# A change to a kernel

A Trainium2 kernel in raw Bass. Each change is traced through the code before it is run; then its result is given, and at the end why.

## The inputs

From the reference program:

~~~python
D_MODEL = 1024
BATCH = 1
SEQ = 256
DEPTH = 2
N_MIXERS = 2
D_FF = 4 * D_MODEL
RMS_EPS = 1e-6
NEG_INF = -1e30
GDN_HEADS = D_MODEL // 128
GDN_DK = 128
GDN_DV = 128
GDN_CONV = 5
GDN_CHUNK = 64
GDN_QKV = GDN_HEADS * (2 * GDN_DK + GDN_DV)
GDN_IN = GDN_QKV + GDN_HEADS * GDN_DV + 4 * GDN_HEADS
DSWA_CONFIGS = ((128, 1), (512, 4), (2048, 16))
DSWA_HEADS_PER_GROUP = 6
DSWA_HEAD_DIM = 64
DSWA_HEADS = len(DSWA_CONFIGS) * DSWA_HEADS_PER_GROUP
DSWA_WIDTH = DSWA_HEADS * DSWA_HEAD_DIM
REL_BUCKETS = 32
REL_MAX_DIST = 1024
N_LAYERS_A = (DEPTH + 1) // 2
N_LAYERS_B = DEPTH // 2
N_HEADS_MLA = 8
QK_NOPE = 64
QK_ROPE = 32
V_HEAD = 64
Q_RANK = 384
KV_RANK = 256
ROPE_THETA = 10000.0
Q_BLOCK = 128
MLA_WIDTH = N_HEADS_MLA * V_HEAD
POOL_WINDOWS = (2, 4, 8, 16)
POOL_GROUPS = 4
POOL_GROUP = 128
POOL_WIDTH = POOL_GROUPS * POOL_GROUP
POOL_OUT_GROUP = D_MODEL // POOL_GROUPS
CONV_HEADS = 8
CONV_HEAD_DIM = 64
CONV_WIDTH = CONV_HEADS * CONV_HEAD_DIM
CONV_K = 3
def setup_inputs(seed=0):
    out = dict(first_inputs(seed))
    for name, value in second_inputs(seed + 1).items():
        if name != "x":
            out[name + "_2"] = value
    return out
def setup_inputs(seed=0):
    import zlib
    import numpy as np
    out = dict(_drawn_inputs(seed))
    spreads = {}
    factors = {'rel_bias': 5.699,
     'gdn_norm_w': 3.651,
     'b_mod_2': 3.316,
     'b_gate_2': 8.0,
     'q_norm_g_2': 8.0,
     'w_uq_2': 2.718,
     'kv_norm_g_2': 8.0,
     'pool_scale_2': 5.067,
     'norm2_g_2': 3.663}
    for name, (base, spread) in spreads.items():
        noise = np.random.default_rng([zlib.crc32(name.encode()), seed]).standard_normal(out[name].shape)
        drawn = base * np.exp(spread * noise) if base else spread * noise
        out[name] = __import__('jax').numpy.asarray(drawn.astype(out[name].dtype))
    for name, factor in factors.items():
        out[name] = (out[name] * factor).astype(out[name].dtype)
    return out
~~~

## The kernel

This version passes the check below. Parts that the changes do not touch are left out, as marked.

~~~python
from contextlib import ExitStack
import math
import numpy as np
import concourse.bass as bass
from concourse import mybir
ALU = mybir.AluOpType
ACT = mybir.ActivationFunctionType
F32 = mybir.dt.float32
I32 = mybir.dt.int32
U32 = mybir.dt.uint32
U8 = mybir.dt.uint8
AX = mybir.AxisListType.X
P = 128
D = 1024
KC = D // P
T = 256
TT = T // P
# ... lines 18 to 23 stand in the diff
TZW = 3 * P
NL = 2
MH, NOPE, ROPE, VH, QR, KVR = 8, 64, 32, 64, 384, 256
DQK = NOPE + ROPE
QKW = QR + KVR
NE, CAP, FF = 16, 32, 1024
C_PU, C_CX, C_CB, C_CC, C_GL = 672, 1184, 1696, 2208, 2720
NEG = -1e30
# ... lines 32 to 38 left out
for _n, _rows in enumerate(ROWS):
# ... lines 40 to 55 left out
def rel_buckets():
    rel = np.arange(-(T - 1), T)
    nb = BUCKETS // 2
    me = nb // 2
    n = np.abs(rel)
    nf = np.maximum(n, 1).astype(np.float32)
    large = me + (np.log(nf / np.float32(me)) / np.float32(math.log(MAX_DIST / me)) * np.float32(nb - me)).astype(np.int32)
    large = np.minimum(large, nb - 1)
    return np.where(rel > 0, nb, 0) + np.where(n < me, n, large)
NREL = 2 * T - 1
def constants():
    i = np.arange(P)
    eye = np.eye(P, dtype=np.float32)
    ones = np.ones((P, P), np.float32)
    cum = np.stack([(i[:, None] <= i[None]), (i[:, None] >= i[None])], 1).astype(np.float32)
    neg = np.where(cum > 0, 0.0, NEG).astype(np.float32)
# ... lines 72 to 84 stand in the diff
        lo, hi = np.clip(t - w // 2, 0, T - 1), np.clip(t + w // 2 - 1, 0, T - 1)
        inside = (t[None] >= lo[:, None]) & (t[None] <= hi[:, None])
        pm[g] = inside / (hi - lo + 1).astype(np.float32)[:, None] - np.eye(T, dtype=np.float32)
    pool = pm.transpose(2, 0, 1).reshape(TT, P, 4, T).transpose(1, 0, 2, 3)
    rel = np.arange(-(T - 1), T)
    onehot = (rel_buckets()[None] == np.arange(BUCKETS)[:, None]).astype(np.float32)
    mask = np.zeros((SH, NREL), np.float32)
    for g, d in enumerate(SDIL):
# ... lines 93 to 99 stand in the diff
def program(nc, A, out, stop=None):
    with ExitStack() as ctx:
        sb = lambda n, s, d=F32: ctx.enter_context(nc.sbuf_tensor(n, s, d))
        sems = {}
        def sem(n):
            if n not in sems:
                sems[n] = ctx.enter_context(nc.semaphore(n))
            return sems[n]
        PS = ctx.enter_context(nc.psum_tensor("psum", [P, 8, 512], F32))
        ring = sb("ring", [P, RING, SLOT])
        X = sb("x_resid", [P, TT, D])
        XN = sb("x_normed", [P, TT, D])
        HT = sb("h_featmajor", [P, KC, T])
        base = sb("base", [P, 2 * P + 18])
        COLS = sb("param_cols", [P, 4 * P])
        MODC = sb("mod_cols", [P, NL, 48])
        CACT = sb("c_act", [P, KC])
# ... lines 117 to 123 stand in the diff
        class Carve:
            def __init__(self, at=0):
                self.at = at
            def __call__(self, *shape, parts=P):
                n = int(np.prod(shape))
                v = ar[0:parts, self.at:self.at + n]
# ... lines 130 to 138 left out
        def bank(b, n=512):
            return PS[:, b, 0:n]
        def pair(b, w):
            return PS[:, b, :].rearrange("p (a w) -> p a w", w=w)
        c = Carve()
        KQT = c(GH, 2, T)
        KN = c(GH, TT, P)
        V = c(GH, TT, P)
# ... lines 147 to 152 stand in the diff
        GC = c(2, 2, 8)
        EG = c(2, 2, 8)
        KD_S = c(2, 2, 8)
        TOT = c(2, 2, 8)
        RQK = c(TT, 16)
        RQV = c(TT, 16)
# ... lines 159 to 163 left out
        OA = Carve(top)
        O_ACC = OA(TT, GH, P)
        GJ = OA.at
        lanes = []
        for _ in range(2):
            lanes.append(dict(DT=OA(4, P), KD=OA(4, 2, P), Tm=OA(4, P), U=OA(4, P)))
        SST = OA(4, P)
        VN = OA(4, P)
        R1 = OA(4, P)
# ... lines 173 to 240 left out
        zero1 = sb("zero", [P, 1])[:]
        GCOL = sb("gate_cols", [P, 16])[:]
        SCL = sb("norm_scale", [P, KC])[:]
        BIA = sb("norm_shift", [P, KC])[:]
        LC = sb("layer_cols", [P, 49])[:]
        PSC, BG, CW, QKG = LC[:, 0:8], LC[:, 8:32], LC[:, 32:44], LC[:, 44:49]
        IDXU = sb("topk_index", [16, CAP], U32)
# ... lines 248 to 257 stand in the diff
            eng.wait_ge(w_full[n % RING], (turns + (n // RING + 1)) * 16)
        def colof(name, i):
            return COLS[:, COL[name] + i:COL[name] + i + 1]
        block = ctx.enter_context(nc.Block())
        FGR2 = GR
        @block.sync
        def _(sp):
            def load(n, src, turns=0, parts=P):
                if n >= RING:
                    sp.wait_ge(w_free[n % RING], turns + n // RING)
                a, b = src.shape[1], src.shape[2]
                dst = ring[0:parts, n % RING, 0:a * b].rearrange("p (a b) -> p a b", b=b)
                sp.dma_start(dst, src).then_inc(w_full[n % RING], 16)
            def dump(n):
                sp.wait_ge(sem("x_ready"), n)
                sp.dma_start(out[0].rearrange("(t p) d -> p t d", p=P), X[:]).then_inc(sem("out_stored"), 16)
                sp.wait_ge(sem("out_stored"), 16)
            def cols(w, a, b):
                return w.rearrange("(k p) n -> p k n", p=P)[:, :, a:b]
            sp.dma_start(base[:], A["k_base"]).then_inc(sem("params_in"), 16)
            for n, group in enumerate(ROWS):
                at = 0
                for name, cnt in group:
                    v = A[name]
                    nd = len(v.shape)
                    flat = v.rearrange({1: "a -> a", 2: "a b -> (a b)", 3: "a b c -> (a b c)", 4: "a b c d -> (a b c d)"}[nd])
                    sp.dma_start(XN[at:at + cnt, 1, n * P:(n + 1) * P],
                                 flat.rearrange("(r w) -> r w", w=P)).then_inc(sem("params_in"), 16)
                    at += cnt
            sp.dma_start(X[:], A["x"][0].rearrange("(t p) d -> p t d", p=P)).then_inc(sem("x_in"), 16)
# ... lines 288 to 293 stand in the diff
            sp.dma_start(ALOG, A["gdn_a_log"].rearrange("a b c -> a (b c)").partition_broadcast(P)[:, 0]).then_inc(sem("gdn_in"), 16)
            for t in range(TT):
                sp.dma_start(POSI[:, t:t + 1], A["positions_2"][0, t * P:(t + 1) * P].rearrange("(p a) -> p a", a=1)).then_inc(sem("gdn_in"), 16)
            for u in range(1, 8):
                load(U_QKV + u, cols(A["gdn_w_in"][0], 512 * u, 512 * (u + 1)))
            load(U_AB, cols(A["gdn_w_in"][0], 4096, 4128))
            def halves(w, u):
                return w[u * 512:(u + 1) * 512, :].rearrange("(k p) n -> p k n", p=P)
            for u in range(2):
                load(U_GOUT + u, halves(A["gdn_w_out"][0], u))
            if stop == "gdn":
                return dump(1)
            def mlp(l):
                w1, w2, wm = A["mlp_w1"][l], A["mlp_w2"][l], A["w_mod_2"][l]
# ... lines 308 to 314 left out
                with sp.Fori(0, 2) as i:
# ... lines 316 to 326 left out
            sp.wait_ge(sem("x_ready"), 2)
            sp.dma_start(ROH[0:BUCKETS, 0:NREL], A["k_onehot"]).then_inc(sem("tables_in"), 16)
            sp.dma_start(RMK[0:SH, 0:NREL], A["k_winmask"]).then_inc(sem("tables_in"), 16)
            sp.dma_start(RTB[0:BUCKETS, :], A["rel_bias"]).then_inc(sem("tables_in"), 16)
            sp.dma_start(RJ, A["k_reverse"]).then_inc(sem("tables_in"), 16)
            sp.dma_start(FGR, A["norm_final"].rearrange("(a d) -> a d", a=1).partition_broadcast(P)[:, 0]).then_inc(sem("fgr_in"), 16)
            w = A["dswa_w_in"][0]
            for u in range(7):
                load(U_SIN + u, cols(w, 512 * u, min(512 * (u + 1), 3456)))
            sp.wait_ge(sem("rel_vec"), 1)
            sp.dma_start(rel_dram, RV[0:SH, 0:NREL]).then_inc(sem("rel_out"), 16)
            sp.wait_ge(sem("rel_out"), 16)
            tz = lambda h: bass.AP(rel_dram.tensor, rel_dram.offset + h * NREL, [[1, P], [1, TZW]])
            for h in range(SH):
                if h >= 2:
                    sp.wait_ge(sem("s_biased"), 2 * (h - 1))
                sp.dma_start(TZ[:, h % 2, :], tz(h)).then_inc(sem(f"tz_in{h % 2}"), 16)
            wo = A["dswa_w_out"][0]
# ... lines 345 to 350 left out
            sp.wait_ge(sem("x_ready"), 5)
            sp.dma_start(POOLM.rearrange("p a b c -> p (a b c)"), A["k_pool"]).then_inc(sem("tables_in"), 16)
            with sp.Fori(0, NL) as L:
# ... lines 354 to 356 left out
                sp.wait_ge(sem("x_ready"), L * 2 + 5)
                sp.dma_start(WPOOL, one(A["w_pool_2"]).rearrange("g c n -> c g n")).then_inc(sem("side_in"), 16)
                sp.dma_start(WR, one(A["w_router_2"]).rearrange("(k p) n -> p k n", p=P)).then_inc(sem("side_in"), 16)
                wi = one(A["w_in_2"])
# ... lines 361 to 363 left out
                ld(V_UQ, one(A["w_uq_2"]).rearrange("(k p) n -> p k n", p=P))
                ld(V_UKV, one(A["w_ukv_2"]).rearrange("(k p) n -> p k n", p=P))
                ld(V_OA, one(A["w_oa_2"]).rearrange("(k p) n -> p k n", p=P))
                for g in range(6):
                    if g == 4:
                        ld(V_OC, one(A["w_oc_2"]).rearrange("(k p) n -> p k n", p=P))
                    ld(V_GL[g], cols(wi, C_GL + 512 * g, C_GL + 512 * (g + 1)))
                for u in range(2):
                    ld(V_OUT + u, halves(one(A["w_out_2"]), u))
                with sp.Fori(0, NE) as e:
                    two = lambda ap: one(ap)[bass.ds(e, 1)][0]
                    for m, name in enumerate(("w_gate_2", "w_up_2")):
                        for u in range(2):
                            load(U_SEC + V_MOE + 2 * m + u, halves(two(A[name]), u), tu + e)
                    for u in range(2):
                        load(U_SEC + V_MOE + 4 + u, cols(two(A["w_down_2"]), 512 * u, 512 * (u + 1)), tu + e)
            sp.wait_ge(sem("x_ready"), 9)
            sp.dma_start(FGR2, A["final_g_2"].rearrange("(a d) -> a d", a=1).partition_broadcast(P)[:, 0]).then_inc(sem("fgr_in"), 16)
            for t in range(TT):
                sp.wait_ge(sem("x_ready"), t + 1 + 9)
                sp.dma_start(out[0, t * P:(t + 1) * P, :], X[:, t, :]).then_inc(sem("out_stored"), 16)
            sp.wait_ge(sem("out_stored"), 16 * TT)
# ... lines 386 to 396 left out
        def _(pe):
# ... lines 398 to 400 left out
            def norm(k):
                pe.wait_ge(sem("xn0"), k + 1)
                for t in range(TT):
                    if t == 1:
                        pe.wait_ge(sem("xn1"), k + 1)
                    for dc in range(KC):
                        o = pair(4 + dc // 2, P)[:, (dc % 2) * 2 + t]
                        ins = nc.tensor.transpose(o, XN[:, t, dc * P:(dc + 1) * P], ident)
# ... lines 409 to 412 left out
            for n, group in enumerate(ROWS):
                cnt = sum(x for _, x in group)
                ins = nc.tensor.transpose(PS[:, 3, n * P:n * P + cnt], XN[0:cnt, 1, n * P:(n + 1) * P], ident[0:cnt, 0:cnt])
# ... lines 416 to 431 left out
            def turn(ch):
# ... lines 433 to 438 left out
                src = KQT[:, ch, 1, :] if ch < GH else KQT[:, ch - GH, 0, :] if ch < 2 * GH else CV[:, ch % 3, :]
                for t in range(TT):
                    ins = nc.tensor.transpose(PS[:, 4 + ch % 2, t * P:(t + 1) * P], src[:, t * P:(t + 1) * P], ident)
# ... lines 442 to 460 left out
            for t in range(TT):
                for k in range(KC):
                    ins = mm(PS[:, 6, t * 32:(t + 1) * 32], HT[:, k, t * P:(t + 1) * P],
# ... lines 464 to 466 left out
            for g in range(4):
                if g >= 2:
                    pe.wait_ge(sem("knt_done"), g - 1)
                for hh in range(2):
                    for t in range(TT):
                        ins = nc.tensor.transpose(pair(4 + g % 2, P)[:, hh * 2 + t], KN[:, 2 * g + hh, t, :], ident)
                ins.then_inc(sem("knt_mm"), 1)
            pe.wait_ge(sem("gs_ready"), 1)
            for d in range(2):
                rhs = GS[:, :, d * 8:(d + 1) * 8]
                mm(PS[:, 7, d * 16:(d + 1) * 16].rearrange("p (a b) -> p a b", b=8), CUM[:, d, :], rhs, start=True, stop=True)
                ins = mm(PS[:, 7, 32 + d * 16:48 + d * 16].rearrange("p (a b) -> p a b", b=8), ones, rhs, start=True, stop=True)
# ... lines 479 to 482 left out
            nlev = len(LEVELS)
            for it in range(4):
                d, hg = it // 2, (it % 2) * 4
                fst, snd = (0, 1) if d == 0 else (1, 0)
                if it >= 1:
                    pe.wait_ge(sem("core_done"), it)
# ... lines 489 to 528 stand in the diff
                    ins = mm(pair(6, P)[:, h], lanes[fst]["U"][:, h], R1[:, h], start=True, stop=True)
                ins.then_inc(sem("vn_mm"), 1)
                pe.wait_ge(sem("vn_out"), 2 * it + 1)
                pe.wait_ge(sem("kdec"), it + 1)
                for h in range(4):
                    ins = mm(pair(7, P)[:, h], lanes[fst]["Tm"][:, h], VN[:, h], start=True, stop=True)
                ins.then_inc(sem("s_mm"), 1)
                for h in range(4):
                    ins = mm(pair(2, P)[:, h], lanes[fst]["KD"][:, h, 1], VN[:, h], start=True, stop=True)
                ins.then_inc(sem("o_mm"), 1)
                pe.wait_ge(sem("s_out"), it + 1)
                for h in range(4):
                    mm(pair(0, P)[:, h], KQT[:, hg + h, 0, snd * P:(snd + 1) * P], SST[:, h], start=True, stop=True)
                    ins = mm(pair(1, P)[:, h], KQT[:, hg + h, 1, snd * P:(snd + 1) * P], SST[:, h], start=True, stop=True)
                ins.then_inc(sem("ks_mm"), 1)
                pe.wait_ge(sem("r1_ready"), 2 * it + 2)
                for h in range(4):
                    ins = mm(pair(6, P)[:, h], lanes[snd]["U"][:, h], R1[:, h], start=True, stop=True)
                ins.then_inc(sem("vn_mm"), 1)
                pe.wait_ge(sem("vn_out"), 2 * it + 2)
                for h in range(4):
                    ins = mm(pair(7, P)[:, h], lanes[snd]["KD"][:, h, 1], VN[:, h], start=True, stop=True)
                ins.then_inc(sem("o_mm"), 1)
            for t in range(TT):
                pe.wait_ge(sem("y_ready"), t + 1)
                for dc in range(KC):
                    ins = nc.tensor.transpose(pair(3 + dc // 2, P)[:, (dc % 2) * 2 + t], XN[:, t, dc * P:(dc + 1) * P], ident)
# ... lines 556 to 570 left out
            def mlp(l):
# ... lines 572 to 582 left out
                def chunk(u, n_up, n_down, turns, mods, first=False, last=False):
# ... lines 584 to 587 left out
                    for t in range(TT):
                        for cc in range(4):
                            ins = nc.tensor.transpose(pair(6 + cc // 2, P)[:, (cc % 2) * 2 + t], RL[:, t, cc * P:(cc + 1) * P], ident)
# ... lines 591 to 598 left out
                with pe.Fori(0, 2) as i:
                    for j in range(3):
# ... lines 601 to 604 left out
                        for cc in range(8):
                            ins = mm(PS[:, 6, cc:cc + 1], MA[cc // 4][:, (cc % 4) * P:(cc % 4 + 1) * P], ones[:, 0:1],
# ... lines 607 to 617 left out
            mm(PS[0:SH, 3, 0:NREL], RTB[0:BUCKETS, :], ROH[0:BUCKETS, 0:NREL], start=True, stop=True).then_inc(sem("rel_mm"), 1)
# ... lines 619 to 633 left out
            for i, (n, a, w, tot, b) in enumerate(((4, 256, 256, 512, 4), (5, 0, 512, 512, 6), (6, 0, 384, 384, 4))):
# ... lines 635 to 688 left out
            with pe.Fori(0, NL) as L:
# ... lines 690 to 834 left out
                for t in range(TT):
                    for k in range(KC):
                        ins = mm(PS[:, 4, t * NE:(t + 1) * NE], HT[:, k, t * P:(t + 1) * P], WR[:, k, :], start=k == 0, stop=k == KC - 1)
                ins.then_inc(sem("router_mm"), 1)
                pe.wait_ge(sem("aff_ready"), L + 1)
                for t in range(TT):
                    ins = nc.tensor.transpose(PS[0:NE, 5, t * P:(t + 1) * P], AFF[:, t, :], ident)
# ... lines 842 to 847 left out
                for dc in range(KC):
                    if dc >= 4:
                        pe.wait_ge(sem(f"xg_out{dc % 2}"), L * 4 + (dc - 4) // 2 + 1)
                    for t in range(TT):
                        ins = mm(bank(dc % 4), XN[:, t, dc * P:(dc + 1) * P], ST[:, t, :], start=t == 0, stop=t == 1)
# ... lines 853 to 856 left out
                for b in range(4):
                    mm(bank(b), zero1.to_broadcast([P, P]), zero1.to_broadcast([P, 512]), start=True, stop=False, skip_group_check=True)
                with pe.Fori(0, NE) as e:
# ... lines 860 to 864 left out
                    for m in range(2):
                        if m == 1:
                            pe.wait_ge(sem("he_ready"), ev + 1)
                        for u in range(2):
                            full(pe, v + 2 * m + u, te)
                            for kk in range(4):
                                for j in range(4):
                                    ins = mm(PS[32 * j:32 * j + 32, 4 + m, 0:T], XGE[:, 4 * u + kk, :],
                                             W(v + 2 * m + u, D)[:, kk, j * T:(j + 1) * T],
                                             start=u == 0 and kk == 0, stop=u == 1 and kk == 3, tile_position=(0, 32 * j),
# ... lines 875 to 877 left out
                    for t in range(TT):
                        ins = nc.tensor.transpose(PS[:, 6, T + t * P:T + (t + 1) * P], SREP[:, t].rearrange("p a b -> p (a b)"), ident)
# ... lines 880 to 882 left out
                    for cc in range(2):
                        ins = nc.tensor.transpose(PS[:, 6, cc * P:(cc + 1) * P], HE[:, cc * P:(cc + 1) * P], ident)
                    ins.then_inc(sem("hte_mm"), 1)
                    pe.wait_ge(sem("hte_out"), ev + 1)
                    for u in range(2):
                        full(pe, v + 4 + u, te)
                        yb = (7, 4)[u]
                        for cc in range(2):
                            for j in range(4):
                                ins = mm(PS[32 * j:32 * j + 32, yb, :], HTE[:, cc, 32 * j:32 * j + 32], W(v + 4 + u, 512)[:, 2 * j + cc, :],
                                         start=cc == 0, stop=cc == 1, tile_position=(0, 32 * j), skip_group_check=True)
# ... lines 894 to 901 left out
        def _(dve):
            v = nc.vector
            settle = v.drain
            def bc(ap, n):
                return ap.unsqueeze(2).to_broadcast([ap.shape[0], ap.shape[1], n])
            def bm(ap, n):
                return ap.unsqueeze(1).to_broadcast([ap.shape[0], n, ap.shape[1]])
            def mean_square(r):
                v.tensor_tensor_reduce(out=XN[:, 1, :], in0=X[:, 1, :], in1=X[:, 1, :], scale=1.0, scalar=0.0,
# ... lines 911 to 915 left out
            def norm(r, j, scale, shift=None):
                mean_square(r)
                v.tensor_scalar(XN[:, 1, :], X[:, 1, :], rstd[:, 1:2], None, ALU.mult).then_inc(sem("xn1"), 1)
# ... lines 919 to 950 left out
            def to_tokens(ch):
                dve.wait_ge(sem("turned"), ch + 1)
                dst = KN[:, ch - GH] if ch < 2 * GH else V[:, ch - 2 * GH]
                v.tensor_copy(dst, pair(4 + ch % 2, P)[:, 0:2]).then_inc(sem("tok_done"), 1)
            for ch in range(24):
                conv(ch)
                if ch - 3 >= GH:
# ... lines 958 to 964 stand in the diff
            s2 = [SPT[:, i, :].rearrange("p (t c) -> p t c", c=16) for i in range(6)]
            v.tensor_tensor(s2[0], ab[:, :, 0:16], bm(DTB, 2), ALU.add)
            settle()
            v.scalar_tensor_tensor(s2[1], s2[0], -1.0, s2[0], ALU.mult, ALU.min).then_inc(sem("decay_in"), 1)
            dve.wait_ge(sem("sq_done"), 16)
            v.tensor_scalar(RQK, RQK, 1e-6, None, ALU.add).then_inc(sem("gdn_ms"), 1)
            dve.wait_ge(sem("gdn_rs"), 1)
            for t in range(TT):
                ins = v.tensor_tensor(KN[:, :, t, :], KN[:, :, t, :], bc(RQV[:, t, 8:16], P), ALU.mult)
# ... lines 974 to 978 left out
            v.reciprocal(BT, s2[4])
            v.scalar_tensor_tensor(GS, s2[5], -1.0, bm(ALOG, 2), ALU.mult, ALU.mult)
            settle()
            v.tensor_copy(TOT[:, 0, 0, 0:1], GS[:, 0, 0:1]).then_inc(sem("gs_ready"), 1)
            for u in range(2):
                for t in range(TT):
                    dve.wait_ge(sem("z_act"), 2 * u + t + 1)
                    z = Z[:, t, u * 512:(u + 1) * 512].rearrange("p (a b) -> p a b", b=P)
                    v.tensor_tensor(z, z, bm(NW, 4), ALU.mult).then_inc(sem("tok_out"), 1)
            dve.wait_ge(sem("cum_mm"), 1)
            flat = lambda a: a.rearrange("p a b c -> p (a b c)")
            v.tensor_copy(flat(GC), PS[:, 7, 0:32])
# ... lines 991 to 997 stand in the diff
                hs = slice(hg, hg + 4)
# ... lines 999 to 1026 stand in the diff
                if d == 0:
                    v.tensor_copy(o, pair(2, P))
                else:
                    v.tensor_tensor(o, pair(2, P), o, ALU.add)
                dve.wait_ge(sem("ks_mm"), it + 1)
                eg = bc(EG[:, d, snd, hs], P)
                v.tensor_tensor(R1, pair(0, P), eg, ALU.mult)
                settle()
                v.tensor_tensor(R1, V[:, hs, snd, :], R1, ALU.subtract)
                settle()
                v.tensor_tensor(R1, R1, bc(BT[:, snd, d * 8 + hg:d * 8 + hg + 4], P), ALU.mult).then_inc(sem("r1_ready"), 1)
                qs = lanes[snd]["Tm"]
                v.tensor_tensor(qs, pair(1, P), eg, ALU.mult)
                settle()
                dve.wait_ge(sem("o_mm"), 2 * it + 2)
                o = O_ACC[:, snd, hs]
                if d == 0:
                    v.tensor_tensor(o, pair(7, P), qs, ALU.add).then_inc(sem("core_done"), 1)
                else:
                    v.tensor_tensor(qs, pair(7, P), qs, ALU.add)
                    settle()
                    v.tensor_tensor(o, o, qs, ALU.add).then_inc(sem("core_done"), 1)
# ... lines 1049 to 1064 left out
            for t in range(TT):
                y = XN[:, t, :].rearrange("p (h e) -> p h e", e=P)
                v.tensor_tensor(y, O_ACC[:, t], bc(fac[:, t * 8:(t + 1) * 8], P), ALU.mult)
                settle()
                v.tensor_tensor(XN[:, t, :], XN[:, t, :], Z[:, t, :], ALU.mult).then_inc(sem("y_ready"), 1)
# ... lines 1070 to 1076 left out
            def mlp(l):
                n0 = U_MLP[l]
                with dve.Fori(0, 2) as i:
                    for j in range(3):
# ... lines 1081 to 1095 left out
                        v.tensor_tensor(MODC[:, l, bass.ds(m * 8, 8)], PS[:, 6, 0:8],
# ... lines 1097 to 1108 left out
            v.tensor_tensor(RV[0:SH, 0:NREL], PS[0:SH, 3, 0:NREL], RMK[0:SH, 0:NREL], ALU.add).then_inc(sem("rel_vec"), 1)
            for i, (n, w, at, b) in enumerate(((4, 256, 0, 4), (5, 512, 256, 6), (6, 384, 768, 4))):
# ... lines 1111 to 1136 left out
            for g in range(3):
                js = slice(g * SGRP, (g + 1) * SGRP)
# ... lines 1139 to 1147 left out
            for g in range(3):
                js = slice(g * SGRP, (g + 1) * SGRP)
                v.tensor_tensor(SC[:, :, js], SC[:, :, js], DEN, ALU.mult)
            settle()
            for t in range(TT):
                o = SO[:, t, :].rearrange("p (h e) -> p h e", e=SE)
                v.tensor_tensor(o, o, bc(SC[:, t, :], SE), ALU.mult).then_inc(sem("y_ready"), 1)
# ... lines 1155 to 1224 left out
            with dve.Fori(0, NL) as L:
# ... lines 1226 to 1337 left out
                v.tensor_reduce(RM, PS[:, 4, 0:TT * NE].rearrange("p (t e) -> p t e", e=NE), AX, ALU.max, negate=True).then_inc(sem("rm"), 1)
# ... lines 1339 to 1345 left out
                v.tensor_copy(AT[0:NE, :], PS[0:NE, 5, 0:T])
# ... lines 1347 to 1358 left out
                eye16 = ident[0:NE, 0:NE].unsqueeze(2).to_broadcast([NE, NE, CAP])
                for j, src in enumerate((IDXF, VALS)):
                    ins = v.tensor_tensor(BD[0:NE, j, :].rearrange("p (e s) -> p e s", s=CAP), bm(src[0:NE, :], NE), eye16, ALU.mult)
# ... lines 1362 to 1374 left out
                with dve.Fori(0, NE) as e:
# ... lines 1376 to 1382 left out
                    for t in range(TT):
                        ins = v.tensor_copy(SREP[:, t], STV[:, t, bass.ds(e * CAP, CAP)].unsqueeze(1).to_broadcast([P, 4, CAP]))
# ... lines 1385 to 1399 left out
        def _(act):
            a = nc.scalar
            settle = a.drain
            def mean_square(r, x_count):
                if x_count is not None:
                    act.wait_ge(sem("x_ready"), x_count)
                a.activation(XN[:, 0, :], X[:, 0, :], ACT.Square, accum_out=ssq[:, 0:1])
                settle()
                a.copy(ajunk[:], ssq[:, 0:1]).then_inc(sem("ssq_act"), 1)
            def norm(r, j, x_count, scale, shift=None):
                mean_square(r, x_count)
                act.wait_ge(sem("rstd_ready"), r + 1)
                a.activation(XN[:, 0, :], X[:, 0, :], ACT.Copy, scale=rstd[:, 0:1]).then_inc(sem("xn0"), 1)
# ... lines 1413 to 1418 left out
            for n, group in enumerate(ROWS):
                cnt = sum(x for _, x in group)
                a.copy(COLS[:, n * P:n * P + cnt], PS[:, 3, n * P:n * P + cnt]).then_inc(sem("cols_ready"), 1)
# ... lines 1422 to 1425 left out
            def conv_in(ch):
# ... lines 1427 to 1429 left out
                a.copy(CP[:, ch % 3, 2:2 + T], bank(ch % 4, T)).then_inc(sem("chunk_out"), 1)
            def silu(ch):
                act.wait_ge(sem("conv_out"), ch + 1)
                dst = KQT[:, ch, 1, :] if ch < GH else KQT[:, ch - GH, 0, :] if ch < 2 * GH else CV[:, ch % 3, :]
                a.activation(dst, CV[:, ch % 3, :], ACT.Silu).then_inc(sem("silu"), 1)
            def squares(ch):
# ... lines 1436 to 1443 left out
                a.copy(ajunk[:], RQK[:, 1, ch:ch + 1]).then_inc(sem("sq_done"), 1)
# ... lines 1445 to 1450 left out
            silu(23)
            for u in range(2):
                for t in range(TT):
                    if t == 0:
                        act.wait_ge(sem("tok_mm"), u + 1)
                    else:
# ... lines 1457 to 1463 stand in the diff
            a.activation(ALOG, ALOG, ACT.Exp)
            settle()
            a.activation(s2[3], s2[2], ACT.Ln, bias=1.0).then_inc(sem("decay_out"), 1)
            for g in range(4):
                act.wait_ge(sem("knt_mm"), g + 1)
                a.copy(KQT[:, 2 * g:2 * g + 2, 0, :], pair(4 + g % 2, T)).then_inc(sem("knt_done"), 1)
            act.wait_ge(sem("decay_in"), 1 + 1)
            a.activation(EG, GC, ACT.Exp)
            a.activation(KD_S, KD_S, ACT.Exp).then_inc(sem("decay_out"), 1)
            for it in range(4):
# ... lines 1474 to 1488 stand in the diff
                        act.wait_ge(sem("o_mm"), 2 * it + 1)
                    a.copy(VN, pair(6, P)).then_inc(sem("vn_out"), 1)
                    if i == 0:
                        act.wait_ge(sem("s_mm"), it + 1)
                        a.copy(SST, pair(7, P)).then_inc(sem("s_out"), 1)
            act.wait_ge(sem("y_turned"), 1)
            for i in (0, 1):
                a.copy(HT[:, 2 * i:2 * i + 2, :], pair(3 + i, T)).then_inc(sem("y_back"), 1)
# ... lines 1497 to 1529 left out
            for ch in range(18):
# ... lines 1531 to 1538 left out
                else:
                    ins = a.copy(SQKT[:, ch, :], src)
                ins.then_inc(sem("chunk_out"), 1)
            for h in range(SH + 1):
# ... lines 1543 to 1547 left out
                if h >= 1:
                    g = h - 1
                    act.wait_ge(sem("p_turned"), g + 1)
                    a.copy(SPT2[:, g % 2], pair(2 + g % 2, T)).then_inc(sem("pt_out"), 1)
# ... lines 1552 to 1554 left out
            for i in (0, 2, 4):
                w = 2 if i < 4 else 1
                a.copy(SOT[:, 2 * i:2 * i + w, :], pair(i, T)[:, 0:w]).then_inc(sem("y_back"), 1)
# ... lines 1558 to 1565 left out
            with act.Fori(0, NL) as L:
# ... lines 1567 to 1569 left out
                for i, (b, w, name, n) in enumerate(((0, QR, "cq_mm", V_CQ), (2, KVR, "kv_mm", V_KV))):
# ... lines 1571 to 1574 left out
                a.copy(ajunk[:], SS2[:, 3:4]).then_inc(sem("sq2"), 1)
                for t in range(TT):
# ... lines 1577 to 1580 left out
                    ins = a.copy(PU[:, t, :], bank(4 + t))
                ins.then_inc(sem("pu_out"), 1)
                spent(act, u2 + V_CX, tu)
                for b in range(2):
                    ins = a.copy(CX[:, 2 * b:2 * b + 2, :], pair(6 + b, T))
# ... lines 1586 to 1589 left out
                for j in range(2):
                    act.wait_ge(sem("mix_mm"), L * 2 + j + 1)
                    a.copy(MIXT[:, 2 * j:2 * j + 2, :], pair(7, T)).then_inc(sem("mix_out"), 1)
# ... lines 1593 to 1597 left out
                for b in range(4):
                    t, h = b // 2, b % 2
                    act.wait_ge(sem("mk_ready"), L * 4 + b + 1)
                    ins = a.copy(MV[:, t, 4 * h:4 * h + 4, :], pair(b, P)[:, :, NOPE:P])
                ins.then_inc(sem("mv_out"), 1)
                for g in range(0, 8, 2):
# ... lines 1604 to 1606 left out
                    a.copy(dst[0:DQK, 2 * gg:2 * gg + 2, :], pair(b, T)[0:DQK]).then_inc(sem("mqk_out"), 1)
                for h in range(MH + 1):
# ... lines 1609 to 1615 left out
                    if h >= 1:
                        g = h - 1
                        act.wait_ge(sem("p_turned"), L * 8 + g + 1 + SH)
                        a.copy(MPT[g % 2], pair(2 + g % 2, T)).then_inc(sem("pt_out"), 1)
                act.wait_ge(sem("m_pv"), L * 2 + 1)
                a.copy(OT[:, 0:2, :], pair(4, T)).then_inc(sem("ot_out"), 1)
# ... lines 1622 to 1630 left out
                a.copy(GR, PS[:, 4:6, :].rearrange("p a b -> p (a b)")).then_inc(sem("gr_out"), 1)
                norm(L * 2 + 6, L * 2 + 5, L * 2 + 6, lambda dc: SCL[:, dc:dc + 1], lambda dc: BIA[:, dc:dc + 1])
                act.wait_ge(sem("rm"), L + 1)
                for t in range(TT):
                    a.activation(AFF[:, t, :], PS[:, 4, t * NE:(t + 1) * NE], ACT.Exp, bias=RM[:, t:t + 1], accum_out=RSM[:, t:t + 1])
                    settle()
                a.copy(ajunk[:], RSM[:, 1:2]).then_inc(sem("aff_exp"), 1)
# ... lines 1638 to 1640 left out
                with act.Fori(0, NE) as e:
# ... lines 1642 to 1649 left out
                    a.copy(S4, PS[:, 6, T:2 * T]).then_inc(sem("s4_out"), 1)
                    act.wait_ge(sem("hte_mm"), ev + 1)
                    a.copy(HTE, pair(6, P)[:, 0:2]).then_inc(sem("hte_out"), 1)
                act.wait_ge(sem("spread"), L * 2 + 2)
                a.copy(GR, PS[:, 6:8, :].rearrange("p a b -> p (a b)")).then_inc(sem("gr_out"), 1)
            mean_square(9, 9)
        @block.gpsimd
        def _(pool):
# ... lines 1658 to 1664 left out
            g.drain()
            def rsqrt(out, x, n):
                return g.tensor_tensor(out, x, nhalf[:, 0:n], ALU.pow)
            def norm(r):
                pool.wait_ge(sem("var_ready"), r + 1)
                rsqrt(rstd[:], var[:], 2).then_inc(sem("rstd_ready"), 1)
# ... lines 1671 to 1676 stand in the diff
                return
            norm(1)
            if stop == "mlp0":
                return
            norm(2)
            norm(3)
# ... lines 1683 to 1695 left out
def kernel(**inputs):
# ... lines 1697 to 1700 left out
    for name, a in [(n, np.ascontiguousarray(inputs[n])) for n in NAMES] + list(constants().items()):
# ... lines 1702 to 1707 left out
~~~

## The check

Each version is built for the chip and then run in the instruction-level simulator with its race detector on. The run must end, and the outputs must be finite and agree with the reference within bounds. A version can fail by a data race, a semaphore race, a deadlock, NaN or inf, wrong values, a read of memory that it has not written, or a refusal by the build. The simulator fills memory that was never written with NaN and refuses most reads of bytes that still belong to an earlier tile.

## Change 1, to the kernel above

~~~diff
--- before.py
+++ after.py
@@ -18,6 +18,9 @@
 EPS = 1e-6
 GH = 8
 LEVELS = (2, 4, 8, 16, 32, 64)
+Q32 = 32
+NSMALL = 4
+NMASK = 2 * 7 * P + 2 * (NSMALL + 1) * Q32
 SH, SE, SGRP, SHALF = 18, 64, 6, 64
 SDIL = (1, 4, 16)
 BUCKETS, MAX_DIST = 32, 1024
@@ -72,13 +75,14 @@
     fr = (10000.0 ** (-np.arange(0, ROPE, 2, dtype=np.float32) / np.float32(ROPE))).astype(np.float32)
     tok = np.stack([i, i + P], 1).astype(np.float32)
     fconst = np.concatenate([eye, ones, np.tile(fr[None], (P, 1)), tok], 1)
-    gconst = np.concatenate([cum.reshape(P, -1), neg.reshape(P, -1)], 1)
+    gconst = np.concatenate([cum.reshape(P, -1), neg.reshape(P, -1), np.tile(eye[:Q32, :Q32], (P // Q32, 1))], 1)
     low = []
     for s in (1,) + LEVELS:
         same = (i[:, None] // (2 * s)) == (i[None] // (2 * s))
         low.append(same & (i[:, None] % (2 * s) >= s) & (i[None] % (2 * s) < s))
     low = np.stack(low, 1)
     masks = np.stack([low, low.transpose(2, 1, 0)], 1).astype(np.float32)
+    small = np.stack([np.tile(masks[:Q32, :, s, :Q32], (P // Q32, 1, 1)) for s in range(NSMALL + 1)], 2)
     t = np.arange(T)
     pm = np.zeros((4, T, T), np.float32)
     for g, w in enumerate((2, 4, 8, 16)):
@@ -93,7 +97,7 @@
         bad = (rel % d != 0) | (np.abs(rel) > SHALF * d)
         mask[g * SGRP:(g + 1) * SGRP, bad] = NEG
     return {
-        "k_base": fconst, "k_gdn": gconst, "k_masks": np.ascontiguousarray(masks.reshape(P, -1)),
+        "k_base": fconst, "k_gdn": gconst, "k_masks": np.concatenate([masks.reshape(P, -1), small.reshape(P, -1)], 1),
         "k_pool": np.ascontiguousarray(pool.reshape(P, -1)).astype(np.float32),
         "k_onehot": onehot, "k_reverse": np.ascontiguousarray(eye[::-1]), "k_winmask": mask,
     }
@@ -117,7 +121,7 @@
         ssq = sb("ssq", [P, 2]); var = sb("var", [P, 2]); rstd = sb("rstd", [P, 2])
         nhalf = sb("neg_half", [P, 64])
         ar = sb("arena", [P, 20480])
-        marks = sb("block_masks", [P, 2 * 7 * P], U8)
+        marks = sb("block_masks", [P, NMASK], U8)
         rel_dram = nc.dram_tensor("rel_scratch", [SH, NREL], F32, kind="Internal").ap()
         ident, ones = base[:, 0:P], base[:, P:2 * P]
         freq, tokid = base[:, 2 * P:2 * P + 16], base[:, 2 * P + 16:2 * P + 18]
@@ -147,6 +151,7 @@
         Z = c(TT, D)
         CUM = c(2, P)
         NEGM = c(2, P)
+        EYE32 = c(Q32)
         NW = c(P)
         GS = c(2, 16)
         BT = c(2, 16)
@@ -248,10 +253,13 @@
         POSI = sb("pos_i", [P, TT], I32)
         rows = ring
         nlev_ = len(LEVELS)
+        small_at = lambda l, i: XN[:, 0, (l * 4 + i) * P:(l * 4 + i + 1) * P].rearrange("p (h c) -> p h c", c=Q32)
+        small = [dict(AN=small_at(l, 0), Tm=small_at(l, 1), U=small_at(l, 2), PP=small_at(l, 3)) for l in range(2)]
+        quads = [slice(Q32 * b, Q32 * (b + 1)) for b in range(4)]
         ajunk = sb("act_junk", [P, 1])
         JUNK = lanes[0]["DT"][:, 0]
         GJUNK = ar[:, GJ:GJ + 2048]
-        MSTAGE = ar[:, GJ + 512:GJ + 512 + 2 * 7 * P]
+        MSTAGE = ar[:, GJ + 512:GJ + 512 + NMASK]
         w_full = [sem(f"w_full{i}") for i in range(RING)]
         w_free = [sem(f"w_free{i}") for i in range(RING)]
         def full(eng, n, turns=0):
@@ -288,6 +296,7 @@
             load(0, cols(A["gdn_w_in"][0], 0, 512))
             sp.dma_start(CUM, A["k_gdn"][:, 0:2 * P].rearrange("p (a b) -> p a b", b=P)).then_inc(sem("gdn_in"), 16)
             sp.dma_start(NEGM, A["k_gdn"][:, 2 * P:4 * P].rearrange("p (a b) -> p a b", b=P)).then_inc(sem("gdn_in"), 16)
+            sp.dma_start(EYE32, A["k_gdn"][:, 4 * P:4 * P + Q32]).then_inc(sem("gdn_in"), 16)
             sp.dma_start(MSTAGE, A["k_masks"]).then_inc(sem("gdn_in"), 16)
             sp.dma_start(NW, A["gdn_norm_w"].partition_broadcast(P)[:, 0]).then_inc(sem("gdn_in"), 16)
             sp.dma_start(DTB, A["gdn_dt_bias"].rearrange("a b c -> a (b c)").partition_broadcast(P)[:, 0]).then_inc(sem("gdn_in"), 16)
@@ -489,40 +498,62 @@
                 for l in range(2):
                     for h in range(4):
                         g = d * 8 + hg + h
-                        mm(pair(3 * l, P)[:, h], GS[:, l, g:g + 1].to_broadcast([P, P]), CUM[:, d, :], start=True, stop=True)
+                        mm(pair(4 * l, P)[:, h], GS[:, l, g:g + 1].to_broadcast([P, P]), CUM[:, d, :], start=True, stop=True)
                     for h in range(4):
                         g = d * 8 + hg + h
-                        mm(pair(3 * l + 1, P)[:, h], BT[:, l, g:g + 1].to_broadcast([P, P]), ident, start=True, stop=True)
+                        mm(pair(4 * l + 1, P)[:, h], BT[:, l, g:g + 1].to_broadcast([P, P]), ident, start=True, stop=True)
                     for h in range(4):
-                        b = (3 * l + 2) if h < 2 else 6 + l
-                        ins = mm(pair(b, P)[:, (h % 2) * 2:(h % 2) * 2 + 2], KQT[:, hg + h, 0, l * P:(l + 1) * P],
+                        ins = mm(pair(4 * l + 2 + h // 2, P)[:, (h % 2) * 2:(h % 2) * 2 + 2], KQT[:, hg + h, 0, l * P:(l + 1) * P],
                                  KQT[:, hg + h, :, l * P:(l + 1) * P], start=True, stop=True)
                     ins.then_inc(sem("core_setup"), 1)
-                for l in range(2):
-                    pe.wait_ge(sem("u_init"), 2 * it + l + 1)
-                    for h in range(4):
-                        ins = nc.tensor.transpose(pair(3 * l, P)[:, h], lanes[l]["U"][:, h], ident)
-                    ins.then_inc(sem("t_init"), 1)
-                for q in range(nlev):
+                for q in range(NSMALL):
                     for l in range(2):
                         if q == 0:
                             pe.wait_ge(sem("t_ready"), 2 * it + l + 1)
                         else:
                             pe.wait_ge(sem("t_grown"), (it * 5 + q - 1) * 2 + l + 1)
                         for h in range(4):
-                            ins = mm(pair(3 * l, P)[:, h], lanes[l]["KD"][:, h, 0], lanes[l]["Tm"][:, h], start=True, stop=True)
+                            for b in range(4):
+                                r = quads[b]
+                                ins = mm(PS[r, 4 * l + b, h * Q32:(h + 1) * Q32], small[l]["AN"][r, h], small[l]["Tm"][r, h],
+                                         start=True, stop=True, tile_position=(Q32 * b, Q32 * b))
                         ins.then_inc(sem("p_mm"), 1)
                     for l in range(2):
                         pe.wait_ge(sem("p_out"), (it * nlev + q) * 2 + l + 1)
                         if q >= 1:
                             pe.wait_ge(sem("u_grown"), (it * nlev + q - 1) * 2 + l + 1)
+                        for h in range(4):
+                            for b in range(4):
+                                r = quads[b]
+                                ins = mm(PS[r, 4 * l + b, P + h * Q32:P + (h + 1) * Q32], small[l]["U"][r, h], small[l]["PP"][r, h],
+                                         start=True, stop=True, tile_position=(Q32 * b, Q32 * b))
+                        ins.then_inc(sem("q_mm"), 1)
+                for q in range(NSMALL, nlev):
+                    for l in range(2):
+                        if q == NSMALL:
+                            pe.wait_ge(sem("expanded"), 2 * it + l + 1)
+                        else:
+                            pe.wait_ge(sem("t_grown"), (it * 5 + q - 1) * 2 + l + 1)
+                        for h in range(4):
+                            ins = mm(pair(4 * l, P)[:, h], lanes[l]["KD"][:, h, 0], lanes[l]["Tm"][:, h], start=True, stop=True)
+                        ins.then_inc(sem("p_mm"), 1)
+                    for l in range(2):
+                        pe.wait_ge(sem("p_out"), (it * nlev + q) * 2 + l + 1)
                         if q < nlev - 1:
                             for h in range(4):
-                                ins = mm(pair(3 * l + 1, P)[:, h], lanes[l]["U"][:, h], lanes[l]["DT"][:, h], start=True, stop=True)
+                                ins = mm(pair(4 * l + 1, P)[:, h], lanes[l]["U"][:, h], lanes[l]["DT"][:, h], start=True, stop=True)
                             ins.then_inc(sem("q_mm"), 1)
-                        for h in range(4):
-                            ins = mm(pair(3 * l + 2, P)[:, h], lanes[l]["DT"][:, h], lanes[l]["U"][:, h], start=True, stop=True)
-                        ins.then_inc(sem("r_mm"), 1)
+                        else:
+                            pe.wait_ge(sem("u_grown"), (it * nlev + q - 1) * 2 + l + 1)
+                            for h in range(4):
+                                ins = mm(pair(4 * l + 2, P)[:, h], lanes[l]["DT"][:, h], lanes[l]["U"][:, h], start=True, stop=True)
+                            ins.then_inc(sem("r_mm"), 1)
+                    if q < nlev - 1:
+                        for l in range(2):
+                            pe.wait_ge(sem("t_grown"), (it * 5 + q) * 2 + l + 1)
+                            for h in range(4):
+                                ins = nc.tensor.transpose(pair(4 * l + 2, P)[:, h], lanes[l]["Tm"][:, h], ident)
+                            ins.then_inc(sem("t_turned"), 1)
                 pe.wait_ge(sem("u_grown"), (it + 1) * nlev * 2)
                 pe.wait_ge(sem("r1_ready"), 2 * it + 1)
                 for h in range(4):
@@ -958,7 +989,7 @@
                     to_tokens(ch - 3)
             for ch in (21, 22, 23):
                 to_tokens(ch)
-            dve.wait_ge(sem("gdn_in"), 16 * 8)
+            dve.wait_ge(sem("gdn_in"), 16 * 9)
             v.tensor_copy(marks[:], MSTAGE)
             spent(dve, U_AB)
             ab = PS[:, 6, 0:64].rearrange("p (t c) -> p t c", c=32)
@@ -991,7 +1022,8 @@
             settle()
             v.tensor_tensor(flat(KD_S), PS[:, 7, 32:64], flat(GC), ALU.subtract).then_inc(sem("decay_in"), 1)
             dve.wait_ge(sem("decay_out"), 1 + 1)
-            masks = marks[:].rearrange("p (w s i) -> p w s i", w=2, s=7)
+            masks = marks[:, 0:2 * 7 * P].rearrange("p (w s i) -> p w s i", w=2, s=7)
+            masks32 = marks[:, 2 * 7 * P:NMASK].rearrange("p (w s i) -> p w s i", w=2, s=NSMALL + 1)
             for it in range(4):
                 d, hg = it // 2, (it % 2) * 4
                 fst, snd = (0, 1) if d == 0 else (1, 0)
@@ -999,28 +1031,51 @@
                 for l in range(2):
                     dve.wait_ge(sem("core_setup"), 2 * it + l + 1)
                     for h in range(4):
-                        ins = v.scalar_tensor_tensor(lanes[l]["DT"][:, h], pair(3 * l, P)[:, h], GC[:, d, l, hg + h:hg + h + 1],
+                        ins = v.scalar_tensor_tensor(lanes[l]["DT"][:, h], pair(4 * l, P)[:, h], GC[:, d, l, hg + h:hg + h + 1],
                                                      NEGM[:, d, :], ALU.subtract, ALU.add)
                     ins.then_inc(sem("dt_in"), 1)
-                    v.tensor_copy(lanes[l]["U"], bm(ident, 4))
-                v.tensor_tensor(R1, V[:, hs, fst, :], bc(BT[:, fst, d * 8 + hg:d * 8 + hg + 4], P), ALU.mult).then_inc(sem("r1_ready"), 1)
                 for l in range(2):
                     dve.wait_ge(sem("dt_out"), 2 * it + l + 1)
                     kd, dt = lanes[l]["KD"], lanes[l]["DT"]
-                    for half, b in ((0, 3 * l + 2), (2, 6 + l)):
-                        v.tensor_tensor(kd[:, half:half + 2], PS[:, b, :].rearrange("p (a b c) -> p a b c", a=2, b=2),
+                    for half in (0, 2):
+                        v.tensor_tensor(kd[:, half:half + 2], PS[:, 4 * l + 2 + half // 2, :].rearrange("p (a b c) -> p a b c", a=2, b=2),
                                         dt[:, half:half + 2].unsqueeze(2).to_broadcast([P, 2, 2, P]), ALU.mult)
                     settle()
-                    v.scalar_tensor_tensor(kd[:, :, 0], kd[:, :, 0], -1.0, pair(3 * l + 1, P), ALU.mult, ALU.mult)
+                    v.scalar_tensor_tensor(kd[:, :, 0], kd[:, :, 0], -1.0, pair(4 * l + 1, P), ALU.mult, ALU.mult)
                     settle()
-                    v.copy_predicated(lanes[l]["U"], bm(masks[:, 1 - d, 0], 4), kd[:, :, 0]).then_inc(sem("u_init"), 1)
-                for q in range(nlev_):
+                    sm = small[l]
+                    for r in quads:
+                        v.tensor_copy(sm["AN"][r], kd[r, :, 0, r])
+                    v.tensor_copy(sm["U"], bm(EYE32, 4))
+                    settle()
+                    v.copy_predicated(sm["U"], bm(masks32[:, 1 - d, 0], 4), sm["AN"])
+                    settle()
+                    v.transpose(sm["Tm"].rearrange("p h c -> p (h c)"), sm["U"].rearrange("p h c -> p (h c)")).then_inc(sem("t_ready"), 1)
+                v.tensor_tensor(R1, V[:, hs, fst, :], bc(BT[:, fst, d * 8 + hg:d * 8 + hg + 4], P), ALU.mult).then_inc(sem("r1_ready"), 1)
+                for q in range(NSMALL):
                     for l in range(2):
-                        if q < nlev_ - 1:
-                            dve.wait_ge(sem("q_mm"), (it * 5 + q) * 2 + l + 1)
-                            v.copy_predicated(lanes[l]["Tm"], bm(masks[:, d, q + 1], 4), pair(3 * l + 1, P)).then_inc(sem("t_grown"), 1)
-                        dve.wait_ge(sem("r_mm"), (it * nlev_ + q) * 2 + l + 1)
-                        v.copy_predicated(lanes[l]["U"], bm(masks[:, 1 - d, q + 1], 4), pair(3 * l + 2, P)).then_inc(sem("u_grown"), 1)
+                        sm = small[l]
+                        dve.wait_ge(sem("q_mm"), (it * 5 + q) * 2 + l + 1)
+                        for b, r in enumerate(quads):
+                            ins = v.copy_predicated(sm["Tm"][r], bm(masks32[r, d, q + 1], 4),
+                                                    PS[r, 4 * l + b, P:2 * P].rearrange("p (h c) -> p h c", c=Q32))
+                        ins.then_inc(sem("t_grown"), 1)
+                        settle()
+                        v.transpose(sm["U"].rearrange("p h c -> p (h c)"), sm["Tm"].rearrange("p h c -> p (h c)")).then_inc(sem("u_grown"), 1)
+                settle()
+                dve.wait_ge(sem("cleared"), it + 1)
+                for l in range(2):
+                    for r in quads:
+                        v.tensor_copy(lanes[l]["Tm"][r, :, r], small[l]["Tm"][r])
+                        ins = v.tensor_copy(lanes[l]["U"][r, :, r], small[l]["U"][r])
+                    ins.then_inc(sem("expanded"), 1)
+                settle()
+                for l in range(2):
+                    dve.wait_ge(sem("q_mm"), (it * 5 + NSMALL) * 2 + l + 1)
+                    v.copy_predicated(lanes[l]["Tm"], bm(masks[:, d, NSMALL + 1], 4), pair(4 * l + 1, P)).then_inc(sem("t_grown"), 1)
+                for l in range(2):
+                    dve.wait_ge(sem("r_mm"), it * 2 + l + 1)
+                    v.copy_predicated(lanes[l]["U"], bm(masks[:, 1 - d, nlev_], 4), pair(4 * l + 2, P)).then_inc(sem("u_grown"), 1)
                 v.tensor_tensor(lanes[fst]["Tm"], KN[:, hs, fst, :], bc(KD_S[:, d, fst, hs], P), ALU.mult).then_inc(sem("kdec"), 1)
                 dve.wait_ge(sem("o_mm"), 2 * it + 1)
                 o = O_ACC[:, fst, hs]
@@ -1457,7 +1512,7 @@
                         spent(act, U_Z + u)
                     a.activation(Z[:, t, u * 512:(u + 1) * 512], bank(2 * u + t), ACT.Silu).then_inc(sem("z_act"), 1)
             act.wait_ge(sem("decay_in"), 1)
-            act.wait_ge(sem("gdn_in"), 16 * 8)
+            act.wait_ge(sem("gdn_in"), 16 * 9)
             s2 = [SPT[:, i, :].rearrange("p (t c) -> p t c", c=16) for i in range(6)]
             a.activation(s2[2], s2[1], ACT.Exp)
             a.activation(s2[4], PS[:, 6, 0:64].rearrange("p (t c) -> p t c", c=32)[:, :, 16:32], ACT.Exp, scale=-1.0)
@@ -1474,15 +1529,21 @@
                 for l in range(2):
                     act.wait_ge(sem("dt_in"), 2 * it + l + 1)
                     a.activation(lanes[l]["DT"], lanes[l]["DT"], ACT.Exp).then_inc(sem("dt_out"), 1)
-                for l in range(2):
-                    act.wait_ge(sem("t_init"), 2 * it + l + 1)
-                    a.copy(lanes[l]["Tm"], pair(3 * l, P)).then_inc(sem("t_ready"), 1)
-                for q in range(nlev_):
+                for q in range(NSMALL):
                     for l in range(2):
                         act.wait_ge(sem("p_mm"), (it * nlev_ + q) * 2 + l + 1)
-                        if q >= 1:
-                            act.wait_ge(sem("r_mm"), (it * nlev_ + q - 1) * 2 + l + 1)
-                        a.copy(lanes[l]["DT"], pair(3 * l, P)).then_inc(sem("p_out"), 1)
+                        for b, r in enumerate(quads):
+                            ins = a.copy(small[l]["PP"][r].rearrange("p h c -> p (h c)"), PS[r, 4 * l + b, 0:P])
+                        ins.then_inc(sem("p_out"), 1)
+                for l in range(2):
+                    act.wait_ge(sem("p_mm"), (it * nlev_ + NSMALL) * 2 + l + 1)
+                    a.copy(lanes[l]["DT"], pair(4 * l, P)).then_inc(sem("p_out"), 1)
+                for l in range(2):
+                    act.wait_ge(sem("t_turned"), 2 * it + l + 1)
+                    a.copy(lanes[l]["U"], pair(4 * l + 2, P)).then_inc(sem("u_grown"), 1)
+                for l in range(2):
+                    act.wait_ge(sem("p_mm"), (it * nlev_ + NSMALL + 1) * 2 + l + 1)
+                    a.copy(lanes[l]["DT"], pair(4 * l, P)).then_inc(sem("p_out"), 1)
                 for i in range(2):
                     act.wait_ge(sem("vn_mm"), 2 * it + i + 1)
                     if i == 1:
@@ -1671,6 +1732,12 @@
             norm(0)
             pool.wait_ge(sem("gdn_ms"), 1)
             rsqrt(RQV.rearrange("p a b -> p (a b)"), RQK.rearrange("p a b -> p (a b)"), 32).then_inc(sem("gdn_rs"), 1)
+            for it in range(4):
+                pool.wait_ge(sem("cleared_ok"), it + 1)
+                for l in range(2):
+                    g.memset(lanes[l]["Tm"], 0.0)
+                    ins = g.memset(lanes[l]["U"], 0.0)
+                ins.then_inc(sem("cleared"), 1)
             pool.wait_ge(sem("gdn_ms"), 1 + 1)
             rsqrt(SPT[:, 2, 0:16], SPT[:, 1, 0:16], 16).then_inc(sem("gdn_rs"), 1)
             if stop == "gdn":
~~~

### Trace

1. The hunks, in order.
 - Constants: `Q32 = 32`, `NSMALL = 4`, `NMASK` = 2·7·128 + 2·5·32 = 1792 + 320 = 2112.
 - `constants()`: `k_gdn` gains 32 columns (four stacked 32×32 identities); `k_masks` gains `small`, 320 columns.
 - `marks` widens to 2112 U8; `EYE32` is carved; `small` views are placed in `XN[:, 0, :]`; `MSTAGE` widens to 2112 words.
 - sync: one more DMA on `gdn_in`, for `EYE32`.
 - PE: the core moves from banks `3*l..` to `4*l..4*l+3`; levels 0–3 become 32×32 tiled matmuls; levels 4–5 stay full; `t_init` and `u_init` go; `expanded` and `t_turned` appear.
 - DVE: small blocks built, DVE transposes, a wait on `cleared`, expansion into `lanes[l]["Tm"]` and `["U"]`, then the last levels.
 - ACT: copies to `PP` per quadrant, then `DT`, `U`, `DT`.
 - Pool: four trips of a wait on `cleared_ok`, four memsets, an increment of `cleared`.

2. Shapes of the constants. `masks` is [128, 2, 7, 128]; `masks[:32, :, s, :32]` is [32, 2, 32], tiled to [128, 2, 32], stacked on axis 2 over 5 values to [128, 2, 5, 32]. That is 320 columns and matches `"p (w s i) -> p w s i", w=2, s=NSMALL + 1`. `k_gdn` is 256 + 256 + 32 wide, and the new load takes columns 512 to 544. Both close.

3. `small_at(l, i)` ends at (1·4 + 3 + 1)·128 = 1024 = D, so the views fit `XN[:, 0]`. Are earlier users of that half finished? The PE transposes it in `norm`, and the in-order PE runs those before `core_setup`, on which DVE waits before writing `small`. Each matmul completes in order by the tensor engine page of the Trainium skill. The next writer of `XN` is `y`, after the core. Closed.

4. `MSTAGE` covers GJ+512 to GJ+2624, that is lane 0's KD, Tm, U and the first 64 words of lane 1's DT (lane 1 starts at GJ+2560). DVE copies it to `marks` after `gdn_in`, before its own DT writes. The `gdn_in` count: CUM, NEGM, EYE32, MSTAGE, NW, DTB, ALOG and two POSI make 9; the waits say `16 * 9`. That closes. The Pool memsets also land on lane 0's Tm and U, so they must follow the copy to `marks`; that ordering rests on `gdn_ms`, which DVE raises after the copy and Pool waits for before its clear loop.

5. Counters per trip of `it`.
 - `p_mm`: q = 0..5, two each, 12; waits use `it * nlev + q`. Agrees.
 - `q_mm`: q = 0..3 and q = 4, two each, 10; waits use `it * 5 + q`. Agrees.
 - `t_grown`: 8 in the small levels plus 2 after, 10. PE at q = 5 waits (it·5 + 4)·2 + l + 1, that is 9 and 10 at it = 0. Agrees.
 - `u_grown`: 8 by DVE, 2 by ACT, 2 by DVE, 12. PE at q = 5 wants 9 and 10, which ACT supplies after `t_turned`, while DVE's last two come only after `r_mm`. Agrees.
 - `r_mm`: 2 per trip, waited as `it * 2 + l + 1`. `p_out`: 8 + 2 + 2 = 12. Agrees.

6. Banks in the small levels, q = 0, l = 0: block b writes quadrant b of bank b, columns 0–127, then 128–255 for the second product. Different row tiles go to different banks, so the PSUM page's row-tile warning is met. ACT reads columns 0–127 after `p_mm`, and PE writes 128–255 only after `p_out`. DVE reads those after `q_mm`, and PE writes the next P only after `t_grown`. Lane 1 uses banks 4–7 in the same way. No collision appears.

7. New operands. AN, Tm, U and PP of one block start on the same quadrant, and `tile_position=(Q32 * b, Q32 * b)` matches both input and output partitions. `v.transpose` over [128, 128] works in 32×32 blocks, which is what four heads of 32 columns in four quadrants need. The `settle()` calls stand between AN, U and the dependent DVE operations. U is overwritten only after `q_mm`, whose matmuls read it. `PP` is rewritten after the next `p_mm`, behind the matmuls that read it. Closed.

8. The clear handshake. DVE, after the four small levels: `dve.wait_ge(sem("cleared"), it + 1)`, so 1 at it = 0. The only printed increment is Pool's `ins.then_inc(sem("cleared"), 1)`, after `pool.wait_ge(sem("cleared_ok"), it + 1)`, which needs 1 at it = 0. Who increments `cleared_ok`?
 - PE's loop: its increments are `core_setup`, `p_mm`, `q_mm`, `t_turned`, `r_mm`, `vn_mm`, `s_mm`, `o_mm`, `ks_mm`. None.
 - DVE's loop: `dt_in`, `t_ready`, `r1_ready`, `t_grown`, `u_grown`, `expanded`, `kdec`, `core_done`. None. The copy into `marks`, `v.tensor_copy(marks[:], MSTAGE)`, carries no increment.
 - ACT's loop: `dt_out`, `p_out`, `u_grown`, `vn_out`, `s_out`. None.
 - sync in the diff increments only `gdn_in`.
 The name occurs once in the diff and in no printed context line. Lines left out are unchanged from a version that has no printed wait on this name; they cannot be read, but the loop bodies where a per-trip release of the old Tm and U would sit are all printed.

9. Could the semaphore begin at 1 or be met by another name? `sem(n)` makes one semaphore per name, and the first use of `"cleared_ok"` just creates it. Nothing printed raises it.

10. Following it forward: Pool stops at its first trip with `cleared_ok` at 0, before `gdn_ms` 2. DVE runs trip 0 through q = 3, with `u_grown` at 8, then stops at `cleared` ≥ 1. PE stops at q = 4 on `expanded` ≥ 1, and ACT on `p_mm` ≥ 9. sync stops at `x_ready` or before it. No engine can release another.

11. Does anything fail earlier? The memsets never run, so they cannot race with `MSTAGE` or the preceding lane readers. The small-level accesses of trip 0 closed in steps 3, 6 and 7, and no illegal operand was found. The expansion that would read uncleared memory is never reached.

12. Ranking: the unsupplied wait on `cleared_ok` is met on every schedule in trip 0 and stops Pool, then DVE, PE and ACT. All other changed counts and banks closed. The remaining doubt is an unseen increment of that name. The forecast is a hang.

Verdict before the run: it deadlocks (chance of passing: 4 in 100).

### Result

The version deadlocked.

~~~text
DeadlockException: Deadlock detected!
simulate(): machine quiescent with 72 timeline(s) still parked — deadlock:
  core 0 I-1299: parked on SemWait { wait: SyncWait { sync_type: semaphore, id: 151, ant_name: Some("expanded"), wait_mode: sem_ge_imm, wait_value: Some(1), wait_reg: None }, receive_overhead_ns: 29 }
  core 0 I-5373: parked on SemWait { wait: SyncWait { sync_type: semaphore, id: 236, ant_name: Some("cleared"), wait_mode: sem_ge_imm, wait_value: Some(1), wait_reg: None }, receive_overhead_ns: 7 }
[cut]
~~~

## Trying a fix

Step 8 found it: `cleared_ok` has no printed increment. I-5373, parked on `cleared` at 1, is DVE before its expansion; I-1299, parked on `expanded` at 1, is PE at q = 4. The release belongs on DVE after `dt_out`, behind the `marks` copy and previous `core_done`.

~~~diff
--- before.py
+++ after.py
@@ -1047,5 +1047,5 @@
                     for r in quads:
                         v.tensor_copy(sm["AN"][r], kd[r, :, 0, r])
-                    v.tensor_copy(sm["U"], bm(EYE32, 4))
+                    v.tensor_copy(sm["U"], bm(EYE32, 4)).then_inc(sem("cleared_ok"), 1)
                     settle()
                     v.copy_predicated(sm["U"], bm(masks32[:, 1 - d, 0], 4), sm["AN"])
@@ -1734,5 +1734,5 @@
             rsqrt(RQV.rearrange("p a b -> p (a b)"), RQK.rearrange("p a b -> p (a b)"), 32).then_inc(sem("gdn_rs"), 1)
             for it in range(4):
-                pool.wait_ge(sem("cleared_ok"), it + 1)
+                pool.wait_ge(sem("cleared_ok"), 2 * it + 2)
                 for l in range(2):
                     g.memset(lanes[l]["Tm"], 0.0)
~~~

DVE now raises `cleared_ok` twice a trip and Pool waits for 2, 4, 6 and 8. Drains put the `marks` copy before the first release; `core_done` through `core_setup` puts the last uses of the old Tm and U before later ones. The next increments follow `cleared`, so the count should not race. The remaining risk is a fault in the small levels or the expansion that the deadlock hid, with numerics never yet compared. A pass is likely. Chance of passing: 82 in 100.

The patched version passed the check.

The pass confirms that two raises of `cleared_ok` per trip, with Pool waiting for `2 * it + 2`, end the deadlock and bring in no detected race; the patched version was not run on a chip. The patch cures the fault. It gives up an earlier start of the clear: an increment on a DVE instruction directly after the `core_setup` waits would already follow the `marks` copy and the previous trip. That earlier place was not run, and the uses of `GJUNK`, which overlaps lane 0's `Tm`, stand in left-out lines.

## Why change 1 failed

A wait for 1 or more on a semaphore that no instruction raises cannot end on any schedule; the rule comes from the code. Before the change nothing was cleared: DVE filled the whole `U` itself, and ACT wrote `Tm` after `t_init`. A chip would hang too (not run): the Trainium skill's page on debugging hangs lists unsatisfiable semaphore waits as a cause.

The trace in hindsight. The forecast was right. Step 8 decided it by listing the increments of the printed core loops, and step 10 predicted the two waits in the message. One clause of step 11 is wrong: the expansion would not read uncleared memory, since its copies read `small` and write the diagonal blocks of `lanes[l]["Tm"]` and `lanes[l]["U"]`; the full matmuls at q = 4 after it would read the uncleared blocks. The forecast does not rest on it. Step 10's "sync stops at `x_ready`" rests on left-out lines, and the printed message does not show it; step 8's absence of an increment elsewhere also rested on left-out lines, a doubt the result settles. That the patched version passes bears out, for the checker, the counts, banks and handshakes of steps 3 to 7.

To carry over. When a change adds a two-way handshake between engines, find the line that increments each new semaphore name; here `cleared` had both ends and `cleared_ok` only its wait.
